# A change to a kernel

A Trainium2 kernel in Tile. Each change is traced through the code before it is run; then its result is given, and at the end why.

## The inputs

From the reference program:

~~~python
D_MODEL = 2048
BATCH = 1
SEQ = 512
DEPTH = 1
D_MIX = D_MODEL
D_RNN = D_MIX // 2
RNN_BLOCKS = 16
RNN_BLOCK = D_RNN // RNN_BLOCKS
CONV_WIDTH = 4
LRU_C = 8.0
MLA_HEADS = 8
QK_NOPE = 128
QK_ROPE = 64
V_HEAD = 128
D_ATT = MLA_HEADS * V_HEAD
Q_LORA = 512
KV_LORA = 512
ROPE_THETA = 10000.0
Q_BLOCK = 128
EPS = 1e-6
IN_SPLITS = (D_RNN, D_RNN, Q_LORA, KV_LORA, QK_ROPE, D_ATT)
D_IN = D_RNN + D_RNN + Q_LORA + KV_LORA + QK_ROPE + D_ATT
ADA_SCALE = 0.5
kernel_name = "hymba_rglru_mla_adaln_layer"
_drawn_inputs = setup_inputs
def setup_inputs(seed: int = 0) -> dict:
    key = jax.random.key(seed)
    ks = jax.random.split(key, 24)
    f32 = jnp.float32
    nrm = lambda k, shape, s: jax.random.normal(k, shape, f32) * s
    gain = lambda k, n: 1.0 + 0.02 * jax.random.normal(k, (DEPTH, n), f32)
    x = jax.random.normal(ks[0], (BATCH, SEQ, D_MODEL), f32)
    c = jax.random.normal(ks[1], (BATCH, D_MODEL), f32)
    offsets = jax.random.randint(ks[2], (BATCH, 1), 0, 1024, dtype=jnp.int32)
    positions = offsets + jnp.arange(SEQ, dtype=jnp.int32)[None, :]
    u = jax.random.uniform(ks[3], (DEPTH, D_RNN), f32, 0.9, 0.999)
    sl = u ** (1.0 / LRU_C)
    lru_lambda = jnp.log(sl) - jnp.log1p(-sl)
    return {
        "x": x,
        "c": c,
        "positions": positions,
        "w_ada": nrm(ks[4], (DEPTH, D_MODEL, 3 * D_MODEL), ADA_SCALE * D_MODEL ** -0.5),
        "b_ada": nrm(ks[5], (DEPTH, 3 * D_MODEL), 0.01),
        "w_in": nrm(ks[6], (DEPTH, D_MODEL, D_IN), D_MODEL ** -0.5),
        "conv_w": nrm(ks[7], (DEPTH, CONV_WIDTH, D_RNN), CONV_WIDTH ** -0.5),
        "conv_b": nrm(ks[8], (DEPTH, D_RNN), 0.01),
        "w_rg_a": nrm(ks[9], (DEPTH, RNN_BLOCKS, RNN_BLOCK, RNN_BLOCK), RNN_BLOCK ** -0.5),
        "b_rg_a": nrm(ks[10], (DEPTH, D_RNN), 0.01),
        "w_rg_x": nrm(ks[11], (DEPTH, RNN_BLOCKS, RNN_BLOCK, RNN_BLOCK), RNN_BLOCK ** -0.5),
        "b_rg_x": nrm(ks[12], (DEPTH, D_RNN), 0.01),
        "lru_lambda": lru_lambda,
        "q_a_norm": gain(ks[13], Q_LORA),
        "w_uq": nrm(ks[14], (DEPTH, Q_LORA, MLA_HEADS * (QK_NOPE + QK_ROPE)), Q_LORA ** -0.5),
        "kv_a_norm": gain(ks[15], KV_LORA),
        "w_ukv": nrm(ks[16], (DEPTH, KV_LORA, MLA_HEADS * (QK_NOPE + V_HEAD)), KV_LORA ** -0.5),
        "q_norm_nope": gain(ks[17], QK_NOPE),
        "q_norm_rope": gain(ks[18], QK_ROPE),
        "k_norm_nope": gain(ks[19], QK_NOPE),
        "k_norm_rope": gain(ks[20], QK_ROPE),
        "w_out": nrm(ks[21], (DEPTH, D_MIX, D_MODEL), D_MIX ** -0.5),
    }
def setup_inputs(seed=0):
    import zlib
    import numpy as np
    out = dict(_drawn_inputs(seed))
    spreads = {}
    factors = {'b_ada': 5.21,
     'conv_b': 8.0,
     'b_rg_a': 200.0,
     'b_rg_x': 64.0,
     'q_a_norm': 8.0,
     'w_uq': 3.6,
     'kv_a_norm': 8.0,
     'q_norm_nope': 8.0,
     'q_norm_rope': 8.0,
     'k_norm_nope': 8.0,
     'k_norm_rope': 8.0}
    for name, (base, spread) in spreads.items():
        noise = np.random.default_rng([zlib.crc32(name.encode()), seed]).standard_normal(out[name].shape)
        drawn = base * np.exp(spread * noise) if base else spread * noise
        out[name] = __import__('jax').numpy.asarray(drawn.astype(out[name].dtype))
    for name, factor in factors.items():
        out[name] = (out[name] * factor).astype(out[name].dtype)
    return out
~~~

## The kernel

This version passes the check below. Parts that the changes do not touch are left out, as marked.

~~~python
import itertools
import math
from contextlib import ExitStack, nullcontext
import numpy as np
import concourse.bass as bass
import concourse.bacc as bacc
import concourse.tile as tile
from concourse import mybir
from concourse.bass_utils import run_bass_kernel_spmd
F32 = mybir.dt.float32
F32R = mybir.dt.float32r
BF16 = mybir.dt.bfloat16
I32 = mybir.dt.int32
AF = mybir.ActivationFunctionType
ALU = mybir.AluOpType
AX = mybir.AxisListType
P = 128
S = 512
# ... lines 19 to 25 stand in the diff
WIDE = (3, 2, 2)
# ... lines 27 to 39 stand in the diff
XSTEPS = (36, 40)
# ... lines 41 to 48 stand in the diff
QUOTA = (13, 6, 5, 6, 10)
MAGIC = 12582912.0
C_BADA, C_CW, C_CB, C_BA, C_BX, C_LAM, C_QA, C_KVA, NVEC = 0, 48, 80, 88, 96, 104, 112, 116, 120
R_QN, R_KN, R_QR, R_KR, R_IF, R_ID, R_MK, NROW = 0, 128, 256, 320, 384, 416, 544, 672
TWO_PI = 2.0 * math.pi
def _cut(v, q):
    return round(v / q) * q
P1C = _cut(TWO_PI, 2.0 ** -9)
P2C = _cut(TWO_PI - P1C, 2.0 ** -21)
P3C = TWO_PI - P1C - P2C
def _mod2pi(v):
    return v - round(v / TWO_PI) * TWO_PI
C20, C8 = _mod2pi(2.0 ** 20), _mod2pi(256.0)
C20H, C8H = _cut(C20, 2.0 ** -9), _cut(C8, 2.0 ** -9)
INV_FREQ = np.array([
    1.0, 0.7498942017555237, 0.5623413324356079, 0.4216965138912201,
    0.3162277638912201, 0.23713736236095428, 0.17782793939113617, 0.1333521455526352,
# ... lines 66 to 72 left out
def body(ctx, nc, tc, a):
    V, G, A, PE, DMA = nc.vector, nc.gpsimd, nc.scalar, nc.tensor, nc.sync
    last_tab = [None]
    def act(out, in_, func, **kw):
        return A.activation(out=out, in_=in_, func=func, **kw)
    def tab(out, in_, func, **kw):
        if last_tab[0] is None:
            i = act(out, in_, func, **kw)
        else:
            with tc.issue_after(last_tab[0]):
                i = act(out, in_, func, **kw)
        last_tab[0] = i.ins if hasattr(i, "ins") else i
        return i
    def stt(out, in0, scalar, in1, op0, op1, **kw):
        return V.scalar_tensor_tensor(out=out, in0=in0, scalar=scalar, in1=in1, op0=op0, op1=op1, **kw)
    mark = [None]
    def behind():
        return tc.issue_after(mark[0]) if mark[0] is not None else nullcontext()
    def ins_of(i):
        return i.ins if hasattr(i, "ins") else i
    def ts(o, i, s1, s2, o0, o1=None):
        if s2 is None:
            return V.tensor_scalar(out=o, in0=i, scalar1=s1, scalar2=None, op0=o0)
        return V.tensor_scalar(out=o, in0=i, scalar1=s1, scalar2=s2, op0=o0, op1=o1)
    def tt(o, x, y, op):
        return V.tensor_tensor(out=o, in0=x, in1=y, op=op)
    def split(hi, lo, src):
        act(hi, src, AF.Copy)
        return tt(lo, src, hi.bitcast(F32), ALU.subtract)
    def mm(out, lhsT, rhs, start, stop, **kw):
        return PE.matmul(out=out, lhsT=lhsT, rhs=rhs, start=start, stop=stop, **kw)
    def mm3(out, wh, wl, xh, xl, start, stop, **kw):
        mm(out, wh, xh, start, False, **kw)
        mm(out, wh, xl, False, False, **kw)
        mm(out, wl, xh, False, stop, **kw)
    def cols(i):
        return slice(i * P, (i + 1) * P)
    def mm_hi(out, wh, c0, xs, start, **kw):
        for i, (xh, xl) in enumerate(xs):
            mm(out, wh[:, cols(c0 + i)], xh, start and i == 0, False, **kw)
            mm(out, wh[:, cols(c0 + i)], xl, False, False, **kw)
    def mm_lo(out, wl, c0, xs, stop, **kw):
        for i, (xh, _) in enumerate(xs):
            last = mm(out, wl[:, cols(c0 + i)], xh, False, stop and i == len(xs) - 1, **kw)
        return last
    def mm3s(out, wh, wl, xs, start, stop):
        mm_hi(out, wh, 0, xs, start)
        mm_lo(out, wl, 0, xs, stop)
    def run(gen):
        for _ in gen:
            pass
    ctx.enter_context(tc.manual_schedule(engines={mybir.EngineType.SP}))
    cst = ctx.enter_context(tc.tile_pool(name="cst", bufs=1))
    pj = ctx.enter_context(tc.tile_pool(name="pj", bufs=1))
    big = ctx.enter_context(tc.tile_pool(name="big", bufs=1))
# ... lines 128 to 130 left out
    wpool = [[wctx.enter_context(tc.tile_pool(name=t, bufs=1)) for t in WT], 2 * S, WIDE]
    p1ctx = ExitStack()
    p1 = p1ctx.enter_context(tc.tile_pool(name="p1", bufs=1))
    cyc = {}
    def banks(**kinds):
        for kind, lst in kinds.items():
            cyc[kind] = itertools.cycle(lst)
    def bank(kind, name):
        return psp.tile([P, S], F32, tag=f"b{next(cyc[kind])}", name=name)
    banks(mm=(0, 1, 2, 3, 4, 5), aux=(6, 7))
    def pjt(n, dt=F32, name=None):
        return pj.tile([P, S], dt, tag=f"pj{n}", name=name or f"pj{n}")
    def bigt(n, name, dt=F32):
        return big.tile([P, 2, S], dt, tag=f"B{n}", name=name)
    raws = itertools.cycle((None, None, None, 16, 17))
    def wtile(tag, name, dt=F32R):
        pools, n, bufs = wpool
        i = WT.index(tag)
        return pools[i].tile([P, n], dt, tag=tag, name=name, bufs=bufs[i])
    def wraw():
        n = next(raws) if wpool[1] > S and extra_raw[0] else None
        return wtile("wraw", "wraw", F32) if n is None else bigt(n, "wraw").rearrange("p k s -> p (k s)")
    extra_raw = [True]
    wlast = [None]
    def wload(src, n, after=None):
        raw = wraw()
        DMA.dma_start(out=raw[:, :n], in_=src)
        hi, lo = wtile("whi", "whi"), wtile("wlo", "wlo")
        act(hi[:, :n], raw[:, :n], AF.Copy)
        with tc.issue_after(after) if after is not None else nullcontext():
            wlast[0] = ins_of(tt(lo[:, :n], raw[:, :n], hi[:, :n].bitcast(F32), ALU.subtract))
        return hi, lo
    NB = 18
    vec = cst.tile([P, NVEC], F32, name="vec")
    row = cst.tile([P, NROW], F32, name="row")
    pos_i = cst.tile([P, NT], I32, name="pos_i")
    ident = row[:, R_ID:R_ID + P]
    ones = cst.tile([P, P], F32, name="ones")
    mhalf = cst.tile([P, 8], F32, name="mhalf")
    mod = cst.tile([P, 48], F32, name="mod")
    modh = cst.tile([P, 48], F32, name="modh")
    rl = cst.tile([P, 2, 2, NT], F32, name="rl")
    qtab = cst.tile([P, 2, NT, 64], F32, name="qtab")
    ktab = pjt(33, F32, "ktab").rearrange("p (f i c) -> p f i c", f=2, i=NT)
    sp8 = cst.tile([P, 8], F32, name="sp8")
    nsp8 = cst.tile([P, 8], F32, name="nsp8")
    kst_h = cst.tile([P, S], F32R, name="kst_h")
    kst_l = cst.tile([P, S], F32R, name="kst_l")
    ccol = p1.tile([P, NK], F32, name="ccol")
    A.dma_start(out=ccol, in_=a["ccol"])
    c4i = bigt(6, "c4i").rearrange("p k s -> p (k s)")[0:4, :S + 4]
    A.dma_start(out=c4i, in_=a["c4i"])
    A.dma_start(out=vec, in_=a["vec"])
    c4, id4 = c4i[:, :S], c4i[:, S:]
    V.memset(ones, 1.0)
    V.memset(mhalf, -0.5)
    def rsq(out, ss, scale, n):
        G.tensor_scalar(out=out, in0=ss, scalar1=scale, scalar2=EPS, op0=ALU.mult, op1=ALU.add)
        G.tensor_tensor(out=out, in0=out, in1=mhalf[:, :n], op=ALU.pow)
    cb = p1.tile([P, 4, S], F32, name="cb")
    ch, cl = (pjt(9 + i, F32R, f"c4{n}")[0:4] for i, n in enumerate("hl"))
    sel = pjt(11, F32R, "sel")[0:4].rearrange("p (q o) -> p q o", q=4)
    junk = p1.tile([P, S], BF16, name="junk")
    V.memset(junk, 1.0)
    banks(cps=(0, 1, 2, 3), mr=(4, 5), un=(6, 4, 5, 0, 1, 2, 3), aux=(7,))
    junk_ps = bank("aux", "junk_ps")
    pe_last = [None]
    def chain(f):
        with tc.issue_after(pe_last[0]) if pe_last[0] is not None else nullcontext():
            i = f()
        pe_last[0] = ins_of(i)
        return i
    def warm(n):
        for _ in range(n):
            chain(lambda: mm(junk_ps, junk[:, :P], junk, True, True))
    xt = {}
    xn = [0]
    def xslot(name):
        n = xn[0]
        xn[0] += 1
        return pjt((36, 37, 34, 35)[n % 4], F32, name)
    def xload(k, keep=False):
        xt[k] = pjt(34 + k, F32, f"x{k}") if keep else xslot(f"x{k}")
        DMA.dma_start(out=xt[k], in_=a["x"][k])
    ttr_last = [None]
    def ttr(t, cv, j, first, last):
        with behind():
            ttr_last[0] = V.tensor_tensor_reduce(
# ... lines 219 to 233 stand in the diff
        tmp = lambda nm: rt["abcde".index(nm) // 4][:, cols("abcde".index(nm) % 4)]
        posf = cst.tile([P, NT], F32, name="posf")
        V.tensor_copy(out=posf, in_=pos_i)
        ang, nn, n2, xx, kk = tmp("a"), tmp("b"), tmp("c"), tmp("d"), tmp("e")
        for i in range(NT):
            ts(ang[:, i * 32:(i + 1) * 32], row[:, R_IF:R_IF + 32], posf[:, i:i + 1], None, ALU.mult)
        def rnd(o, i, s):
            ts(o, i, s, MAGIC, ALU.mult, ALU.add)
            ts(o, o, -MAGIC, None, ALU.add)
        def fma(o, i, s, o2):
            stt(o, i, s, o2, ALU.mult, ALU.add)
        rnd(nn, ang, 1.0 / 256.0)
        fma(ang, nn, -256.0, ang)
        rnd(n2, nn, 1.0 / 4096.0)
        fma(nn, n2, -4096.0, nn)
        ts(xx, n2, C20H, None, ALU.mult)
        fma(xx, nn, C8H, xx)
# ... lines 251 to 258 left out
        tt(xx, xx, ang, ALU.add)
# ... lines 260 to 262 left out
        ts(xx, xx, 3.1415925, -3.1415925, ALU.min, ALU.max)
        sn, cs = nn, n2
        tab(sn, xx, AF.Sin)
        tab(cs, xx, AF.Sin, scale=0.5)
        tt(cs, cs, cs, ALU.mult)
        ts(cs, cs, -2.0, 1.0, ALU.mult, ALU.add)
        sm = (128 + 64) ** -0.5
        ts(row[:, R_QN:R_QN + P], row[:, R_QN:R_QN + P], sm, None, ALU.mult)
        ts(row[:, R_QR:R_QR + 64], row[:, R_QR:R_QR + 64], sm, None, ALU.mult)
        for t, g0 in ((qtab, R_QR), (ktab, R_KR)):
            for f, sc in enumerate((cs, sn)):
                for hf in range(2):
                    gv = row[:, g0 + 32 * hf:g0 + 32 * hf + 32].rearrange("p (o c) -> p o c", o=1)
                    tt(t[:, f, :, 32 * hf:32 * hf + 32], sc.rearrange("p (i c) -> p i c", i=NT),
                       gv.broadcast_to([P, NT, 32]), ALU.mult)
    def setup_sp():
        lam = vec[:, C_LAM:C_LAM + 8]
        tmp = lambda nm: cst.tile([P, 8], F32, name="sp" + nm)
        ab, s, y, y2, acc, rc = (tmp(x) for x in "abcdef")
        ts(rc, lam, -1.0, None, ALU.mult)
        tt(ab, lam, rc, ALU.max)
        tab(s, ab, AF.Sigmoid, scale=-1.0)
        ts(rc, s, -1.0, 2.0, ALU.mult, ALU.add)
        V.reciprocal(out=rc, in_=rc)
        tt(y, s, rc, ALU.mult)
        tt(y2, y, y, ALU.mult)
        V.memset(acc, 1.0 / 17.0)
        for kx in range(7, -1, -1):
            tt(acc, acc, y2, ALU.mult)
            ts(acc, acc, 1.0 / (2 * kx + 1), None, ALU.add)
        tt(acc, acc, y, ALU.mult)
        ts(rc, lam, -1.0, 0.0, ALU.mult, ALU.max)
        ts(rc, rc, 8.0, None, ALU.mult)
# ... lines 296 to 327 stand in the diff
    V.tensor_copy(out=ch, in_=c4)
# ... lines 329 to 335 stand in the diff
    cps = [bank("cps", "cb_ps") for _ in range(4)]
    def spread(r, qs=range(4)):
        for q in qs:
            chain(lambda: mm(cps[q], sel[:, q], r, r is ch, r is cl))
    for b in range(NK):
        if b == NK // 2:
            spread(ch)
        chain(lambda: mm(mr_ps[0:1, 0:P], ccol[:, b:b + 1], m0[:, b], b == 0, b == NK - 1))
    mrow = pjt(12, F32, "mrow")[0:1, 0:P]
    V.tensor_copy(out=mrow, in_=mr_ps[0:1, 0:P])
    spread(cl, range(2))
# ... lines 347 to 444 stand in the diff
    def row_sums(n, tie=None):
        while summed[0] < n:
            row_load()
            mark[0] = wlast[0] if tie is None else tie
# ... lines 449 to 527 stand in the diff
        hl_ = wtile("whi", "wkhl")
        w3 = hl_[:, :kc * P].rearrange("p (k h c) -> p k h c", k=kc, h=2)
# ... lines 530 to 608 stand in the diff
    AL = [FREE[9 + i] for i in range(2)]
    xcn, aln = [0], [0]
    def half(tags, cnt, cache, name):
        n = cnt[0]
        cnt[0] += 1
        if n % 2 == 0:
            cache[0] = bigt(tags[(n // 2) % len(tags)], name)
        return cache[0][:, n % 2]
    xcc, alc = [None], [None]
    def tmp(name):
        return rg.tile([P, S], F32, tag="t", name=name, bufs=4)
    def rg_conv(m):
        w = lambda t: vec[:, C_CW + 8 * t + m:C_CW + 8 * t + m + 1]
        x = slot[XR + m]
        xc = half(XC, xcn, xcc, "xc")
        act(xc, x, AF.Identity, scale=w(3), bias=vec[:, C_CB + m:C_CB + m + 1])
        for s in (1, 2, 3):
            stt(xc[:, s:S], x[:, 0:S - s], w(3 - s), xc[:, s:S], ALU.mult, ALU.add)
        xs = rg.tile([P, 2, S], F32R, tag="xs", name="xs", bufs=2)
        xh, xl = xs[:, 0], xs[:, 1]
        split(xh, xl, xc)
        raw = rg.tile([P, 256], F32, tag="graw", name="graw", bufs=2)
        DMA.dma_start(out=raw, in_=a["wrg"][m])
        gh = rg.tile([P, 256], F32R, tag="gh", name="gh", bufs=2)
        gl = rg.tile([P, 256], F32R, tag="gl", name="gl", bufs=2)
        split(gh, gl, raw)
        pr = bank("aux", "pr")
        mm3(pr, gh[:, 0:P], gl[:, 0:P], xh, xl, True, True)
        pi = bank("aux", "pi")
        mm3(pi, gh[:, P:2 * P], gl[:, P:2 * P], xh, xl, True, True)
        tab(x, pr, AF.Sigmoid, bias=vec[:, C_BA + m:C_BA + m + 1])
        ig = tmp("ig")
        tab(ig, pi, AF.Sigmoid, bias=vec[:, C_BX + m:C_BX + m + 1])
        tt(xc, ig, xc, ALU.mult)
        return xc
    def rg_decay(m):
        r = slot[XR + m]
        al = half(AL, aln, alc, "al")
        tab(al, r, AF.Exp, scale=nsp8[:, m:m + 1])
        tab(r, r, AF.Tanh, scale=sp8[:, m:m + 1])
        a2 = tmp("a2")
        act(a2, al, AF.Square)
        stt(r, a2, 1.0, r, ALU.add, ALU.mult)
        return al
    def rg_scan(m, xc, al):
        r = slot[XR + m]
        tt(xc, r, xc, ALU.mult)
        V.tensor_tensor_scan(out=r, data0=al, data1=xc, initial=0.0, op0=ALU.mult, op1=ALU.add)
    def lat_stat(sq0, j, src):
        if j == 0:
            act(sq0, src, AF.Square)
            return
        sq = tmp("lsq")
        act(sq, src, AF.Square)
        tt(sq0, sq0, sq, ALU.add)
        if j == 3:
            ps = bank("aux", "lps")
            for i in range(NT):
                mm(ps[:, i:i + 1], sq0[:, i * P:(i + 1) * P], ones[:, 0:1], True, True)
            return ps
    def lat_fin(ps, which):
        ss = cst.tile([P, NT], F32, name=f"ls{which}")
        V.tensor_copy(out=ss, in_=ps[:, 0:NT])
        rsq(rl[:, which, 0, :], ss, 1.0 / 512.0, NT)
        tt(rl[:, which, 1, :], rl[:, which, 0, :], rl[:, which, 0, :], ALU.mult)
    def lat_split(hi, lo, src, gcol):
        act(hi, src, AF.Copy, scale=vec[:, gcol:gcol + 1])
        stt(lo, src, vec[:, gcol:gcol + 1], hi.bitcast(F32), ALU.mult, ALU.subtract)
# ... lines 677 to 681 left out
    def latent(m, base, which, hi, lo, gcol, cache=[None]):
# ... lines 683 to 685 left out
        lps = lat_stat(cache[0], j, slot[m])
# ... lines 687 to 704 left out
        V.tensor_reduce(out=sk, in_=q3, axis=AX.X, op=ALU.add)
# ... lines 706 to 729 left out
    banks(mm=(0, 1, 2, 3), aux=(4, 5, 6, 7))
# ... lines 731 to 751 left out
        for n0, t0 in ((7, 0), (15, 4)):
# ... lines 753 to 768 left out
    wpool[:] = [[ctx.enter_context(tc.tile_pool(name=t + "n", bufs=1)) for t in WT], S, NARROW]
    p3ctx = ExitStack()
    p3 = p3ctx.enter_context(tc.tile_pool(name="p3", bufs=1))
# ... lines 772 to 778 left out
    def produce(g):
# ... lines 780 to 784 left out
        def unit(name, n, xh, xl, fin):
            held = {}
            def piece(pb, u, ks, kn, ph):
# ... lines 788 to 790 left out
                wh, wl = held[k]
# ... lines 792 to 800 left out
            for u in range(2):
                pb = [bank("u", "u" + name) for _ in range(2)]
                ks = (0, 1, 2, 3) if u == 0 else (3, 2, 1, 0)
# ... lines 804 to 817 left out
            s = p3.tile([P, 4], F32, tag="hs", name="hs", bufs=2)
# ... lines 819 to 848 left out
        def qrope(pb, u):
            if u == 0:
                qs.append(p3.tile([P, S], F32, tag="qs", name="qs"))
# ... lines 852 to 890 left out
    def attend(g):
        kT, qT, qp, vt4 = grp[g]
        for hd in range(2):
            h = 2 * g + hd
            PT = p3.tile([P, NT, S], F32, tag="PT", name="PT")
            def block(i):
# ... lines 897 to 906 left out
                V.tensor_tensor_reduce(out=sp[:, :n], in0=sp[:, :n], in1=mask[:, S - n:], op0=ALU.add, op1=ALU.min,
                                       scale=-1.0, scalar=3e38, accum_out=nm)
# ... lines 909 to 944 left out
    def oproj(m, k0, k1, first, last, kind="oa"):
# ... lines 946 to 952 left out
        wh, wl = wload(a["wout"][m][:, k0 * P:k1 * P], (k1 - k0) * P)
        xs = [(yh[k], yl[k]) for k in range(k0, k1)]
# ... lines 955 to 972 left out
    ring.append(lambda: p3.tile([P, 2, S], F32, tag="ada3", name="ada"))
# ... lines 974 to 1001 left out
    def paced():
        st = 0
# ... lines 1004 to 1010 left out
    def fillers():
        for n, m in enumerate(MORDER[24:]):
            steps = proj_last(24 + n, "f", ((0, 4), (4, 7)))
# ... lines 1014 to 1021 left out
        at = None
# ... lines 1023 to 1062 left out
    def ticks(prod, att, n, quota):
        for f in prods:
            run(f)
# ... lines 1066 to 1068 left out
        if prod is None and att is not None:
            next(fill, None)
            done[0] += 1
        for s in range(n):
            advance()
            want = -(-8 * (s + 1) // n) if prod is not None else 0
            while pc < want:
                next(prod, None)
                pc += 1
            if att is not None:
                next(att, None)
            while done[0] < f0 + quota * (s + 1) // n:
                next(fill, None)
# ... lines 1082 to 1085 left out
    while pipe:
        advance()
        next(fill, None)
    run(fill)
    def ofin(m, ps):
        r = xo[m // 2][:, m % 2]
        for i, t in enumerate(HV if m == order[-1] else [slice(0, S)]):
            stt(r[:, t], (ps if m != order[-1] else ops[m, i])[:, t], mod[:, 32 + m:33 + m], r[:, t], ALU.mult, ALU.add)
            A.dma_start(out=a["out"][m][:, t], in_=r[:, t])
    for m in order[4 + NPRE:4 + NPRE + NPOST]:
        oproj(m, 8, 12, True, False)
        half.add(m)
    wh, wl = wload(a["wlast"], 4 * P)
    for n, m in enumerate(order):
        if n < 4:
            mm3(ops[m], wh[:, cols(n)], wl[:, cols(n)], yh[15], yl[15], False, True)
        ks = [] if n < 4 else [(15, 16)] if m in half3 else [(12, 16)] if m in half else [(8, 12), (12, 16)]
        if m not in acc and m not in half:
            ks = [(0, 4), (4, 8)] + ks
        while gated[0] < 2 * n + 2:
            gates(32)
        for k0, k1 in ks:
            gates(min(32, gated[0] + 1))
            oproj(m, k0, k1, k0 == 0 or (m in acc and k0 == 8), k1 == 16)
        if nload[0] < min(8, n // 2 + 2):
            oload()
        if m in acc:
            tt(acc[m], ops[m], acc[m], ALU.add)
            ofin(m, acc[m])
        else:
            ofin(m, ops.get(m))
    p3ctx.close()
def _layout(x, c, positions, w_ada, b_ada, w_in, conv_w, conv_b, w_rg_a, b_rg_a, w_rg_x, b_rg_x, lru_lambda,
            q_a_norm, w_uq, kv_a_norm, w_ukv, q_norm_nope, q_norm_rope, k_norm_nope, k_norm_rope, w_out):
    f = np.float32
    con = np.ascontiguousarray
    d = {}
    d["x"] = con(x[0].T).reshape(NK, P, S)
    d["xtok"] = con(x[0]).reshape(NT, P, D)
    d["c"] = con(c).reshape(4, S)
    d["c4i"] = np.concatenate([d["c"], np.eye(4, dtype=f)], axis=1)
    d["ccol"] = con(c.reshape(NK, P).T)
    d["ada0"] = con(w_ada[0].reshape(NK, P, 3, D)[:, :, 1, :P].transpose(1, 0, 2))
    d["pos"] = con(positions[0].reshape(NT, P).T)
    d["ada"] = con(w_ada[0].T).reshape(48, P, D)
    w = w_in[0]
    cols = np.concatenate([w[:, 0:2048], w[:, 2048:2560], w[:, 2560:3072], w[:, 3136:4160]], axis=1)
    c4 = cols.reshape(NK, P, 32, P)
    c4 = c4[:, :, list(MORDER)]
    def groups(k0, k1, n0, n1, G):
        t = c4[k0:k1, :, n0:n1].reshape(k1 - k0, P, (n1 - n0) // G, G, P)
# ... lines 1137 to 1154 stand in the diff
    g = np.zeros((8, P, 2, P), f)
    for m in range(8):
        for gi, wr in enumerate((w_rg_a[0], w_rg_x[0])):
            for b in range(2):
                g[m, b * 64:(b + 1) * 64, gi, b * 64:(b + 1) * 64] = wr[2 * m + b]
    d["wrg"] = g.reshape(8, P, 256)
    kv = w_ukv[0].reshape(4, P, 4, 2, 2, P)
    d["wkv"] = con(kv.transpose(2, 1, 0, 4, 3, 5)).reshape(4, P, 2048)
    uq = w_uq[0].reshape(4, P, 4, 2, 192).transpose(2, 1, 0, 3, 4)
    parts = [uq[..., 0:128].reshape(4, P, 4, 256), uq[..., 128:192].reshape(4, P, 4, 128)]
    d["wq"] = con(np.concatenate(parts, axis=-1)).reshape(4, P, 1536)
    d["wlast"] = con(w_out[0][15 * P:, NACC * P:(NACC + 4) * P])
    d["wout"] = con(w_out[0].reshape(16, P, 16, P).transpose(2, 1, 0, 3)).reshape(16, P, 2048)
    v = np.zeros((P, NVEC), f)
    v[:, 0:48] = b_ada[0].reshape(48, P).T
    v[:, C_CW:C_CW + 32] = conv_w[0].reshape(4, 8, P).transpose(2, 0, 1).reshape(P, 32)
    for col, arr in ((C_CB, conv_b), (C_BA, b_rg_a), (C_BX, b_rg_x), (C_LAM, lru_lambda)):
        v[:, col:col + 8] = arr[0].reshape(8, P).T
    for col, arr in ((C_QA, q_a_norm), (C_KVA, kv_a_norm)):
        v[:, col:col + 4] = arr[0].reshape(4, P).T
    d["vec"] = v
    r = np.zeros((P, NROW), f)
    for col, arr in ((R_QN, q_norm_nope), (R_KN, k_norm_nope), (R_QR, q_norm_rope), (R_KR, k_norm_rope)):
        r[:, col:col + arr.shape[1]] = arr[0][None, :]
    r[:, R_IF:R_IF + 32] = INV_FREQ[None, :]
    r[:, R_ID:R_ID + P] = np.eye(P, dtype=f)
    r[:, R_MK:R_MK + P] = np.triu(np.full((P, P), -1e30, f), 1)
    d["row"] = r
    return d
def kernel(**inputs):
# ... lines 1185 to 1193 left out
    o = np.asarray(r.results[0]["out"]).reshape(D, S)
    return np.ascontiguousarray(o.T).reshape(1, S, D)
~~~

## The check

Each version is built for the chip and then run in the instruction-level simulator with its race detector on. The run must end, and the outputs must be finite and agree with the reference within bounds. A version can fail by a data race, a semaphore race, a deadlock, NaN or inf, wrong values, a read of memory that it has not written, or a refusal by the build. The simulator fills memory that was never written with NaN and refuses most reads of bytes that still belong to an earlier tile. Tile gives a tile its slot at its first write; tiles of one tag take their slots in the order in which the code first writes them, while other ready work may be reordered; a deadlock over slots is found when the kernel is built.

## Change 1, to the kernel above

~~~diff
--- before.py
+++ after.py
@@ -19,7 +19,7 @@
 D = 2048
 NK = D // P
 NT = S // P
-CHUNKS = ((0, 2), (2, 2), (4, 5), (9, 7))
+KE, KM = 4, 9
 KRS = ((0, 4), (4, 5), (9, 7))
 EPS = 1e-6
 MLA_H = 8
@@ -27,13 +27,10 @@
 NARROW = (6, 3, 3)
 NPRE = 1
 NPOST = 2
-NU = 24
-NF = 8
-PLAN = {0: "cqq", 1: "sq", 2: "wq", 4: "q", 6: "q", 8: "wq", 10: "q"}
 NS = 8
-NRB = 6
+N1 = 16
 GROUP = (4, 2, 1, 1)
-RSTEPS = {1: 4, 2: 5, 3: 6, 4: 12, 5: 14, 6: 14, 7: 15, 8: 15}
+RS2 = {0: 8, 1: 9, 2: 11, 3: 12, 4: 13, 5: 15, 6: 16, 7: 17, 8: 17}
 MORDER = tuple(range(8)) + tuple(range(20, 24)) + tuple(range(16, 20)) + tuple(range(8, 16)) + tuple(range(24, 32))
 TK = (7, 10, 10, 10, 10)
 GSTART = 20
@@ -41,8 +38,6 @@
 P0 = 8
 SETUP = (2, 6)
 WARM = (8, 2)
-SQ_V = (1, 3, 5, 7)
-EV_V = (2, 5, 8, 17)
 NACC = 6
 GRATE = 1.1
 BANKS = dict(u=(0, 1, 3), f=(2,), sc=(4, 5), tp=(6,), op=(6,), tq=(7,), oa=(2, 3, 0, 1, 7, 4, 5, 6))
@@ -219,15 +214,6 @@
                 out=t, in0=t, in1=cv, op0=ALU.mult, op1=ALU.add, scale=1.0,
                 scalar=vec[:, C_BADA + j:C_BADA + j + 1] if first else modh[:, j:j + 1],
                 accum_out=(mod if last else modh)[:, j:j + 1])
-    def ada(j, parts=(4,)):
-        t = p1.tile([P, 4, S], F32, tag="ada", name="ada", bufs=3)
-        n0 = 0
-        for w in parts:
-            c = slice(n0, n0 + w)
-            DMA.dma_start(out=t[:, c], in_=a["ada"][j][:, n0 * S:(n0 + w) * S].rearrange("p (k s) -> p k s", k=w))
-            ttr(t[:, c], cb[:, c], j, n0 == 0, n0 + w == 4)
-            n0 += w
-            yield
     def setup_rope():
         t2 = bigt(NK - 1, "rt")
         rt = [t2[:, i] for i in range(2)]
@@ -296,32 +282,22 @@
         stt(sp8, acc, 16.0, rc, ALU.mult, ALU.add)
         ts(nsp8, sp8, -1.0, None, ALU.mult)
     ss8 = p1.tile([P, 8], F32, name="ss8")
-    sqj, sqv = (bigt(n, "sqj").rearrange("p k s -> p (k s)") for n in (15, 14))
     def xsq(n):
         i, j = n // 2, n % 2
-        t = bigt((2, 3, 8, 9, 10, 11, 12, 13)[n], "xtok").rearrange("p k s -> p (k s)")
+        t = bigt((4, 5, 7, 8, 13, 14)[n % 6], "xtok").rearrange("p k s -> p (k s)")
         DMA.dma_start(out=t, in_=a["xtok"][i][:, j * 1024:(j + 1) * 1024])
-        s = ss8[:, j * 4 + i:j * 4 + i + 1]
-        if n in SQ_V:
-            with behind():
-                V.tensor_tensor_reduce(out=sqv, in0=t, in1=t, op0=ALU.mult, op1=ALU.add, scale=1.0, scalar=0.0,
-                                       accum_out=s)
-        else:
-            act(sqj, t, AF.Square, accum_out=s)
+        act(bigt(15, "sqj").rearrange("p k s -> p (k s)"), t, AF.Square, accum_out=ss8[:, j * 4 + i:j * 4 + i + 1])
     hh, hl = {}, {}
-    KT0 = CHUNKS[0][1]
     XR, GR, QC, KVC, GA, KR = 0, 8, 16, 20, 24, 32
-    wu = [pjt(24 + i, F32, "wu") for i in range(NF // 4)]
-    def wu_load(n):
-        DMA.dma_start(out=wu[n], in_=a["winu"][n])
+    wu = bigt(0, "wu")[:, 0]
+    x0t, xst = bigt(1, "x0"), bigt(2, "xs0")
     m0 = p1.tile([P, 4, S], F32, tag="ada", name="m0", bufs=3).rearrange("p k s -> p (k s)")
     m0 = m0.rearrange("p (b f) -> p b f", b=NK)
     for q in range(2):
         DMA.dma_start(out=m0[:, 8 * q:8 * q + 8], in_=a["ada0"][:, 8 * q:8 * q + 8])
-    xt[0] = pjt(30, F32, "x0")
+    xt[0] = x0t[:, 0]
     DMA.dma_start(out=xt[0], in_=a["x"][0])
-    for n in range(NF // 4):
-        wu_load(n)
+    DMA.dma_start(out=wu, in_=a["winu"])
     tab(ccol, ccol, AF.Silu)
     V.tensor_copy(out=sel, in_=id4.rearrange("p (q o) -> p q o", o=1).broadcast_to([4, 4, P]))
     tab(c4, c4, AF.Silu)
@@ -329,7 +305,7 @@
     tt(cl, c4, ch.bitcast(F32), ALU.subtract)
     tab(p1.tile([P, 1], F32, name="sqrt0"), ones[:, 0:1], AF.Sqrt)
     ts(vec[:, 16:32], vec[:, 16:32], 1.0, None, ALU.add)
-    x0b = pjt(28, F32, "x0b")
+    x0b = x0t[:, 1]
     act(x0b, xt[0], AF.Copy, scale=vec[:, 16:17])
     warm(WARM[0])
     mr_ps, m0_ps = bank("mr", "mr_ps"), bank("mr", "m0_ps")
@@ -347,98 +323,34 @@
     chain(lambda: mm(m0_ps[:, 0:1], mrow, ones[0:1, 0:1], True, True))
     spread(cl, range(2, 4))
     warm(WARM[1])
-    xs0 = pjt(31, F32, "xs0")
+    xs0 = xst[:, 0]
     mark[0] = ins_of(stt(xs0, xt[0], m0_ps[:, 0:1], x0b, ALU.mult, ALU.add))
-    xs0h, xs0l = pjt(26, F32R, "xs0h"), pjt(27, F32R, "xs0l")
-    slot = {m: pjt(m) for m in MORDER[:NU]}
-    wuw = []
-    def wuw_load(n):
-        wuw.append(wload(a["winv"][n], 8 * P))
-    def proj_raw(n):
-        ps = bank("un", "pu")
-        if n < NF:
-            chain(lambda: mm(ps, wu[n // 4][:, cols(n % 4)], xs0, True, True))
-        else:
-            wh, wl = wuw[(n - NF) // 8]
-            c = cols((n - NF) % 8)
-            chain(lambda: mm(ps, wh[:, c], xs0h, True, False))
-            chain(lambda: mm(ps, wh[:, c], xs0l, False, False))
-            chain(lambda: mm(ps, wl[:, c], xs0h, False, True))
-        with behind():
-            if n in EV_V:
-                V.tensor_copy(out=slot[MORDER[n]], in_=ps)
+    eh = {}
+    def early(k):
+        t = bigt(9 + k, f"e{k}", F32R)
+        eh[k] = t[:, 0], t[:, 1]
+    early(0)
+    split(*eh[0], xs0)
+    with behind():
+        for q in range(4):
+            if q % 2:
+                V.tensor_copy(out=cb[:, q], in_=cps[q])
             else:
-                act(slot[MORDER[n]], ps, AF.Copy)
-    xsteps = iter(range(8))
-    for n in range(NU - NRB):
-        for what in PLAN.get(n, ()):
-            if what == "q":
-                xsq(next(xsteps))
-            elif what == "w":
-                wuw_load(len(wuw))
-            elif what == "c":
-                with behind():
-                    for q in range(4):
-                        if q % 2:
-                            V.tensor_copy(out=cb[:, q], in_=cps[q])
-                        else:
-                            act(cb[:, q], cps[q], AF.Copy)
-            else:
-                with behind():
-                    split(xs0h, xs0l, xs0)
-        proj_raw(n)
-    DMA.dma_start(out=ident, in_=a["row"][:, R_ID:R_ID + P])
-    shift0 = ada(0, (3, 1))
-    vx, yx, tx, rx = (p1.tile([P, NT], F32, name=n) for n in ("vx", "yx", "tx", "rx"))
-    tt(vx, ss8[:, 0:4], ss8[:, 4:8], ALU.add)
-    ts(vx, vx, 1.0 / D, EPS, ALU.mult, ALU.add)
-    V.reciprocal(out=tx, in_=vx)
-    tab(yx, tx, AF.Sqrt)
-    tt(tx, yx, yx, ALU.mult)
-    stt(tx, tx, -0.5, vx, ALU.mult, ALU.mult)
-    stt(rx, tx, 1.5, yx, ALU.add, ALU.mult)
-    ix = p1.tile([P, NT], F32, name="ix")
-    mark[0] = ins_of(tt(ix, vx, rx, ALU.mult))
-    def spread_col(ps, col):
-        for i in range(NT):
-            chain(lambda: mm(ps[:, cols(i)], col[:, i:i + 1].broadcast_to([P, P]), ident, True, True))
-    ib_ps = bank("aux", "ib_ps")
-    spread_col(ib_ps, ix)
-    run(shift0)
-    ib = bigt(7, "ib")[:, 0]
-    rb = p1.tile([P, S], F32, name="rb")
-    for n in range(NU - NRB, NU):
-        proj_raw(n)
-    act(ib, ib_ps, AF.Copy)
-    KZ = sum(CHUNKS[1])
+                act(cb[:, q], cps[q], AF.Copy)
+        tt(mod[:, 16:17], m0_ps[:, 0:1], vec[:, 16:17], ALU.add)
     def make_h(k):
-        if 0 < k < KT0:
-            yield from ada(16 + k, (2, 2))
-            yield from ada(k, (2, 2))
         x, sc, sh = xt[k], mod[:, 16 + k:17 + k], mod[:, k:k + 1]
         t = bigt(k, f"h{k}", F32R)
         hh[k], hl[k] = t[:, 0], t[:, 1]
-        if k < KZ:
-            if k:
-                act(x, x, AF.Copy, scale=sc)
-                stt(x, ib, sh, x, ALU.mult, ALU.add)
-            else:
-                stt(x, ib_ps, sh, xs0, ALU.mult, ALU.add)
-            act(hh[k], x, AF.Copy)
-            i = tt(hl[k], x, hh[k].bitcast(F32), ALU.subtract)
-            if k < KT0:
-                mark[0] = wlast[0] = ins_of(i)
-        else:
-            stt(x, x, sc, rb, ALU.mult, ALU.mult)
-            act(hh[k], x, AF.Identity, bias=sh)
-            stt(hl[k], x, sh, hh[k].bitcast(F32), ALU.add, ALU.subtract)
-        yield
-    rows = [f + k for k in range(KT0, NK) for f in (16, 0)]
+        stt(x, x, sc, rb, ALU.mult, ALU.mult)
+        act(hh[k], x, AF.Identity, bias=sh)
+        stt(hl[k], x, sh, hh[k].bitcast(F32), ALU.add, ALU.subtract)
+    rows = [16 + k for k in range(1, KE)] + list(range(KE)) + [f + k for k in range(KE, NK) for f in (16, 0)]
     tiles, loaded, summed = [], [0], [0]
     def row_load():
         j = rows[loaded[0]]
-        if j >= 16:
-            xload(j - 16)
+        if j < KE or j >= 16:
+            xload(j % 16)
         tiles.append(p1.tile([P, 4, S], F32, tag="ada", name="ada", bufs=3))
         DMA.dma_start(out=tiles[-1], in_=a["ada"][j].rearrange("p (k s) -> p k s", k=4))
         loaded[0] += 1
@@ -449,79 +361,73 @@
             j = rows[summed[0]]
             ttr(tiles.pop(0), cb, j, True, True)
             summed[0] += 1
-            if j < 16:
-                run(make_h(j))
-    NCH = len(CHUNKS)
-    slot.update({m: pjt(m) for m in range(33) if m not in slot})
-    def evac(ci, m, ps):
-        if ci == 0:
-            act(slot[m], ps, AF.Copy)
-        else:
-            tt(slot[m], ps, slot[m], ALU.add)
-    def hs(ci):
-        k0, kc = CHUNKS[ci]
-        return [(hh[k], hl[k]) for k in range(k0, k0 + kc)]
-    def kept(ci, m, p):
-        if ci == 2:
-            tt(p, slot[m], rb, ALU.mult)
-        elif ci:
-            act(p, slot[m], AF.Copy)
-    def store(ci, m, p):
-        n = MORDER.index(m)
-        if ci == 2 and n < NU:
-            act(slot[m], p, AF.Identity, bias=b0[:, n:n + 1])
-        else:
-            act(slot[m], p, AF.Copy)
-    def proj_group(ci, ms, src, ks):
-        kc = len(ks)
-        xs = [(hh[k], hl[k]) for k in ks]
+            if 16 < j < 16 + KE:
+                k = j - 16
+                early(k)
+                act(eh[k][0], xt[k], AF.Copy, scale=mod[:, j:j + 1])
+                stt(eh[k][1], xt[k], mod[:, j:j + 1], eh[k][0].bitcast(F32), ALU.mult, ALU.subtract)
+            elif j < 16:
+                make_h(j)
+    slot = {m: pjt(m) for m in range(33)}
+    banks(mm=(6, 4, 5, 7, 0, 1, 2, 3))
+    def hs(k0, k1):
+        return [(hh[k], hl[k]) for k in range(k0, k1)]
+    def preload(m, p):
+        tt(p, slot[m], rb, ALU.mult)
+    def store(m, p):
+        act(slot[m], p, AF.Copy)
+    def group(ms, parts, again=False):
         ps = [bank("mm", "pp") for _ in ms]
-        for m, p in zip(ms, ps):
-            kept(ci, m, p)
-        kw = dict(skip_group_check=ci > 0)
-        wh, wl = wload(src, len(ms) * kc * P)
-        for i, p in enumerate(ps):
-            mm_hi(p, wh, i * kc, xs, not ci, **kw)
-        for i, m in enumerate(ms):
-            mm_lo(ps[i], wl, i * kc, xs, True, **kw)
-            store(ci, m, ps[i])
-    def proj_stream(ci, ms, src, ks, ahead):
+        if again:
+            for m, p in zip(ms, ps):
+                preload(m, p)
+        kw = dict(skip_group_check=again)
+        for n, (src, xs) in enumerate(parts):
+            kc, end = len(xs), n == len(parts) - 1
+            wh, wl = wload(src, len(ms) * kc * P)
+            for i, p in enumerate(ps):
+                mm_hi(p, wh, i * kc, xs, not again and n == 0, **kw)
+            for i, m in enumerate(ms):
+                mm_lo(ps[i], wl, i * kc, xs, end, **kw)
+                if end:
+                    store(m, ps[i])
+    def stream(ms, src, ks, xs, ahead):
         ps = [bank("mm", "pp") for _ in ms]
-        for m, p in zip(ms, ps):
-            kept(ci, m, p)
-        kw = dict(skip_group_check=ci > 0)
         tail = [None]
         for j, k in enumerate(ks):
             tie = wlast[0]
-            if not ci:
-                ahead(k)
-            x, end = [(hh[k], hl[k])], j == len(ks) - 1
+            x, end = [xs[k]], j == len(ks) - 1
             for n in range(len(ms) // 4):
-                wh, wl = wload(src[j, n], 4 * P, None if k else mark[0])
                 q = range(4 * n, 4 * n + 4)
+                if xs is eh and not k and not n:
+                    for i in q:
+                        chain(lambda: mm(ps[i], wu[:, cols(i)], xs0, True, False))
+                    continue
+                wh, wl = wload(src[j, n], 4 * P)
                 for i in q:
                     with tc.issue_after(tail[0]) if end and tail[0] is not None else nullcontext():
-                        mm_hi(ps[i], wh, i % 4, x, not ci and j == 0, **kw)
+                        mm_hi(ps[i], wh, i % 4, x, j == 0)
                     if end:
-                        tail[0] = ins_of(mm_lo(ps[i], wl, i % 4, x, True, **kw))
-                        store(ci, ms[i], ps[i])
+                        tail[0] = ins_of(mm_lo(ps[i], wl, i % 4, x, True))
+                        store(ms[i], ps[i])
                 if not end:
                     for i in q:
-                        mm_lo(ps[i], wl, i % 4, x, False, **kw)
-            if ci:
-                ahead(k, tie)
+                        mm_lo(ps[i], wl, i % 4, x, False)
+            ahead(k, tie)
     def proj_last(n, kind, parts):
         ps = bank(kind, "pp")
-        kc = CHUNKS[LC][1]
+        m = MORDER[n]
         for k0, k1 in parts:
-            wh, wl = wload(a[f"win{LC}"][n, :, k0 * P:k1 * P], (k1 - k0) * P)
-            mm3s(ps, wh, wl, hs(LC)[k0:k1], k0 == 0, k1 == kc)
-            if k1 == kc:
-                evac(LC, MORDER[n], ps)
+            wh, wl = wload(a["win3"][n, :, k0 * P:k1 * P], (k1 - k0) * P)
+            mm3s(ps, wh, wl, hs(KM + k0, KM + k1), k0 == 0, KM + k1 == NK)
+            if KM + k1 == NK:
+                if n < N1:
+                    stt(slot[m], ps, b0[:, n:n + 1], slot[m], ALU.add, ALU.add)
+                else:
+                    tt(slot[m], ps, slot[m], ALU.add)
             yield
     def proj_kr(ci):
         k0, kc = KRS[ci]
-        xs = [(hh[k], hl[k]) for k in range(k0, k0 + kc)]
         ps = bank("mm", "pk")
         raw = wraw()
         DMA.dma_start(out=raw[:, :kc * 64], in_=a[f"wkr{ci}"])
@@ -530,79 +436,97 @@
         r3 = raw[:, :kc * 64].rearrange("p (k c) -> p k c", k=kc)
         act(w3[:, :, 0], r3, AF.Copy)
         tt(w3[:, :, 1], r3, w3[:, :, 0].bitcast(F32), ALU.subtract)
-        if ci == 1:
-            tt(slot[KR], slot[KR], rb, ALU.mult)
-        for i, (h, l) in enumerate(xs):
+        for i, (h, l) in enumerate(hs(k0, k0 + kc)):
             mm(ps, hl_[:, cols(i)], h, i == 0, False)
             mm(ps, hl_[:, cols(i)], l, False, i == kc - 1)
-        evac(ci, KR, ps)
-    NCH = len(CHUNKS)
-    LC = NCH - 1
-    def first_ahead(k):
+        if ci:
+            tt(slot[KR], ps, slot[KR], ALU.add)
+        else:
+            act(slot[KR], ps, AF.Copy)
+    def spread_col(ps, i, col):
+        mm(ps[:, cols(i)], col.broadcast_to([P, P]), ident, not i, i == NT - 1, skip_group_check=True)
+    rb = p1.tile([P, S], F32, name="rb")
+    b0 = p1.tile([P, N1], F32, name="b0")
+    def root():
+        vx, yx, tx, rx = (p1.tile([P, NT], F32, name=n) for n in ("vx", "yx", "tx", "rx"))
+        tt(vx, ss8[:, 0:4], ss8[:, 4:8], ALU.add)
+        ts(vx, vx, 1.0 / D, EPS, ALU.mult, ALU.add)
+        V.reciprocal(out=tx, in_=vx)
+        tab(yx, tx, AF.Sqrt)
+        tt(tx, yx, yx, ALU.mult)
+        stt(tx, tx, -0.5, vx, ALU.mult, ALU.mult)
+        stt(rx, tx, 1.5, yx, ALU.add, ALU.mult)
+        ps = bank("mm", "rb_ps")
+        for i in range(NT):
+            spread_col(ps, i, rx[:, i:i + 1])
+        act(rb, ps, AF.Copy)
+    def bias(n):
+        t = bigt(13 + n % 2, "w0t")
+        DMA.dma_start(out=t, in_=a["w0t"][n].rearrange("p (k s) -> p k s", k=2))
+        with tc.issue_after(wlast[0]):
+            for i in range(2):
+                V.tensor_tensor_reduce(out=t[:, i], in0=t[:, i], in1=shrow, op0=ALU.mult, op1=ALU.add,
+                                       scale=1.0, scalar=0.0, accum_out=b0[:, 2 * n + i:2 * n + i + 1])
+    nsq = [0]
+    def squares(n):
+        while nsq[0] < min(8, n):
+            xsq(nsq[0])
+            nsq[0] += 1
+            if nsq[0] == 8:
+                root()
+    def ahead1(k, tie):
+        row_sums(min(k + 1, 3), tie)
         if k:
-            xload(k)
-            run(make_h(k))
-    run(make_h(0))
-    sh_ps = bank("un", "sh_ps")
-    chain(lambda: mm(sh_ps[:, 0:P], mod[:, 0:1].broadcast_to([P, P]), ident, True, True))
-    shrow = p1.tile([P, P], F32, name="shrow")
-    act(shrow, sh_ps[:, 0:P], AF.Copy)
-    banks(mm=(0, 1, 2, 3, 4, 5, 6, 7))
-    proj_stream(0, MORDER[NU:NU + NS], a["wins0"], (0, 1), first_ahead)
-    row_sums(1)
-    b0 = p1.tile([P, NU], F32, name="b0")
-    row_sums(2)
-    with behind():
-        V.reciprocal(out=rb, in_=ib)
-    def bias0():
-        for n0 in range(0, NU, 8):
-            n1 = min(NU, n0 + 8)
-            t = bigt(13 + n0 // 8, "w0t").rearrange("p k s -> p (k s)")
-            DMA.dma_start(out=t[:, :(n1 - n0) * P], in_=a["w0t"][:, n0 * P:n1 * P])
-            with behind():
-                for n in range(n0, n1):
-                    c = cols(n - n0)
-                    V.tensor_tensor_reduce(out=t[:, c], in0=t[:, c], in1=shrow, op0=ALU.mult, op1=ALU.add,
-                                           scale=1.0, scalar=0.0, accum_out=b0[:, n:n + 1])
-            yield
-    def ahead(k, tie):
-        row_sums(RSTEPS[k], tie)
-        if k >= 5:
-            next(bias, None)
-    bias = bias0()
-    ks = tuple(range(1, sum(CHUNKS[1])))
-    proj_stream(1, MORDER[:NS], a["wins1"], ks, ahead)
-    steps = [(MORDER[NS + 2 * g:NS + 2 * g + 2], a["win1a"][g], ks) for g in range((NU - NS) // 2)]
-    steps += [(MORDER[NU + 2 * g:NU + 2 * g + 2], a["win1"][g], ks[1:]) for g in range((32 - NU) // 2)]
-    n0, n1 = summed[0], 12
-    for g, st in enumerate(steps):
-        proj_group(1, *st)
-        row_sums(n0 + (n1 - n0) * (g + 1) // len(steps))
-        if g == len(steps) // 2:
-            proj_kr(0)
-    DMA.dma_start(out=row[:, :R_ID], in_=a["row"][:, :R_ID])
-    DMA.dma_start(out=row[:, R_MK:], in_=a["row"][:, R_MK:])
-    DMA.dma_start(out=pos_i, in_=a["pos"])
-    ks = tuple(range(CHUNKS[2][0], sum(CHUNKS[2])))
-    proj_stream(2, MORDER[:NS], a["wins2"], ks, ahead)
-    n0, n1 = summed[0], 2 * (NK - KT0)
-    for g in range(32 - NS):
-        if g == 12:
-            proj_kr(1)
+            squares(k)
+    stream(MORDER[:NS], a["winsa"], range(KE), eh, ahead1)
+    DMA.dma_start(out=ident, in_=a["row"][:, R_ID:R_ID + P])
+    es = [eh[k] for k in range(KE)]
+    ng = (N1 - NS) // 2
+    for g in range(ng):
+        squares(3 + 3 * (g + 1))
+        group(MORDER[NS + 2 * g:NS + 2 * g + 2], [(a["wina"][g], es)])
+        if nsq[0] == 8:
+            row_sums(3 + 2 * (g - 1))
+    def ahead2(k, tie):
+        row_sums(RS2[k], tie)
+    class late(dict):
+        def __missing__(self, k):
+            return hh[k], hl[k]
+    stream(MORDER[N1:N1 + NS], a["winsb"], range(KM), late(), ahead2)
+    n0 = summed[0]
+    steps = [(MORDER[n:n + 1], n - N1 - NS, False) for n in range(N1 + NS, 32)]
+    steps += [(MORDER[n:n + 1], n, True) for n in range(N1)]
+    for g, (ms, n, again) in enumerate(steps):
         if g == SETUP[0]:
             with tc.issue_after(wlast[0]):
                 setup_sp()
         if g == SETUP[1]:
             with tc.issue_after(wlast[0]):
                 setup_rope()
-        proj_group(2, MORDER[NS + g:NS + g + 1], a["win2"][g], ks)
-        if g < 31 - NS:
-            row_sums(n0 + (n1 - n0) * (g + 1) // (31 - NS))
+        if again:
+            group(ms, [(a["winc"][n], hs(KE, KM))], True)
+        else:
+            group(ms, [(a["winf"][n, :, :KE * P], hs(0, KE)), (a["winf"][n, :, KE * P:], hs(KE, KM))])
+        if g == 0:
+            proj_kr(0)
+            DMA.dma_start(out=row[:, :R_ID], in_=a["row"][:, :R_ID])
+            DMA.dma_start(out=row[:, R_MK:], in_=a["row"][:, R_MK:])
+            DMA.dma_start(out=pos_i, in_=a["pos"])
+        if g == 2:
+            ps, shrow = bank("mm", "sh_ps"), bigt(15, "shrow")[:, 0]
+            for i in range(KE):
+                spread_col(ps, i, mod[:, i:i + 1])
+            act(shrow, ps, AF.Copy)
+        if g == 4:
+            proj_kr(1)
+        if 6 <= g < 6 + N1 // 2:
+            bias(g - 6)
+        row_sums(n0 + (len(rows) - n0) * (g + 1) // len(steps))
     p1ctx.close()
     extra_raw[0] = False
     rgctx = ExitStack()
     rg = rgctx.enter_context(tc.tile_pool(name="rg", bufs=1))
-    LK0 = CHUNKS[-1][0]
+    LK0 = KM
     FREE = list(range(LK0)) + list(range(16, NB))
     kvt = [bigt(FREE[i], f"kvt{i}", F32R) for i in range(5)]
     XC = [FREE[5 + i] for i in range(4)]
@@ -1137,18 +1061,14 @@
         return con(t.transpose(2, 1, 3, 0, 4)).reshape((n1 - n0) // G, P, G * (k1 - k0) * P)
     def pieces(k0, k1, n0, n1):
         return con(c4[k0:k1, :, n0:n1].reshape(k1 - k0, P, (n1 - n0) // 4, 4 * P).transpose(0, 2, 1, 3))
-    d["winu"] = pieces(0, 1, 0, NF)[0]
-    d["winv"] = pieces(0, 1, NF, NU)[0].reshape(2, -1, P, 4 * P).transpose(0, 2, 1, 3).reshape(2, P, -1)
-    d["w0t"] = con(c4[0, :, :NU].transpose(2, 1, 0)).reshape(P, NU * P)
-    d["wins0"] = pieces(0, 2, NU, NU + NS)
-    kn = sum(CHUNKS[1])
-    d["wins1"] = pieces(1, kn, 0, NS)
-    d["win1a"] = groups(1, kn, NS, NU, 2)
-    d["win1"] = groups(2, kn, NU, 32, 2)
-    k0, k1 = CHUNKS[2][0], sum(CHUNKS[2])
-    d["wins2"] = pieces(k0, k1, 0, NS)
-    d["win2"] = groups(k0, k1, NS, 32, 1)
-    d["win3"] = groups(CHUNKS[3][0], NK, 0, 32, 1)
+    d["winu"] = pieces(0, 1, 0, 4)[0, 0]
+    d["winsa"] = pieces(0, KE, 0, NS)
+    d["wina"] = groups(0, KE, NS, N1, 2)
+    d["winsb"] = pieces(0, KM, N1, N1 + NS)
+    d["winf"] = groups(0, KM, N1 + NS, 32, 1)
+    d["winc"] = groups(KE, KM, 0, N1, 1)
+    d["win3"] = groups(KM, NK, 0, 32, 1)
+    d["w0t"] = con(c4[:KE, :, :N1].reshape(KE * P, N1 // 2, 2, P).transpose(1, 3, 2, 0)).reshape(N1 // 2, P, -1)
     kr4 = w[:, 3072:3136].reshape(NK, P, 64)
     for ci, (k0, kc) in enumerate(KRS):
         d[f"wkr{ci}"] = con(kr4[k0:k0 + kc].transpose(1, 0, 2)).reshape(P, kc * 64)
~~~

### Trace

1. The hunks in order.
 - Constants: `CHUNKS`, `NU`, `PLAN` and `RSTEPS` give way to `KE, KM = 4, 9`, `N1 = 16` and `RS2`.
 - `ada` is gone, and `xsq` runs on ScalarE over tags B4, 5, 7, 8, 13, 14 with junk in B15.
 - `wu`, `x0t` and `xst` move to B0, B1 and B2. `early(k)` uses B9 to B12.
 - `make_h` has one form, and `rows` is reordered.
 - `stream`, `group`, `proj_last`, `proj_kr`, `root` and `bias` are new or changed. `rb` and `b0` are `p1` tiles.
 - The step loop adds `shrow` in B15. The layout gives `winu`, `winsa`, `wina`, `winsb`, `winf`, `winc` and `w0t`.

2. Algebra. For the first 16 outputs, chunks 0..3 sum W·(x·sc). `preload` multiplies by `rb`, chunks 4..8 add full h, and `proj_last` adds chunks 9..15 and `b0`. The missing term is W·shift over k<4. `bias` forms it from `w0t[n]`, viewed as [128, 2, 512], times `shrow`, whose columns 128i.. hold shift chunk i. The two agree, two outputs per call over eight calls.

3. First stream. Does `eh[k]` exist in time? `ahead1(0)` sums row 17 and makes `eh[1]`, `ahead1(1)` makes `eh[2]`, `ahead1(2)` makes `eh[3]`. At k=0, n=0, four FP32 matmuls use `wu` and `xs0` with start True. The n=1 half uses `eh[0]`, written by `split`. `winu` is `pieces(0, 1, 0, 4)[0, 0]`, [128, 512], which matches `wu`. Each bank gets its stop at k=3. Closed.

4. Row order. `rows` is 17, 18, 19, 0, 1, 2, 3, then 20, 4, 21, 5 and so on: 3+4+24 = 31. Row 16 comes from `m0`, with `tt(mod[:, 16:17], ...)`. Groups g=2 and g=3 reach 5 and 7, giving h0..h3. `squares(9)` at g=1 caps at 8 and runs `root`, so `rb` precedes the first `make_h`. In `RS2`, 9 after k=1 gives h4, 11 gives h5, 13 after k=4 gives h6, 15 after k=5 gives h7, 17 after k=7 gives h8. Each precedes its use; `late` looks it up lazily.

5. PSUM in `spread_col`. Only i=0 has `start`. The Trainium skill's PSUM page says `first_mm` clears the whole bank in the written quadrants, so the three disjoint column blocks overwrite with bits clear. `ident` is loaded before `root`. The operands are ready together and the coded order puts i=0 first. The form matches the page's first idiom for groups sharing a bank.

6. Weight widths. `wina`: 2·4·128 = 1024, equal to 2S. `winf` splits into 512 and 640; `winc` is 640. They fit. `p1` replaces small tiles with small tiles, so no space sum is needed.

7. B tags. h0..h2 wait for `wu`, `x0t` and `xs0`, all finished in the first stream. h4, h5, h7 and h8 follow the last `xsq`. h9 to h12 follow the last read of `eh`, in group g=3. `bias` covers g=6..13 on B13/B14; h13 needs summed 27, which 17 + 14(g+1)//24 reaches at g=17. No overlap.

8. B15. `shrow` is written at g=2 and read by `bias` at g=6..13. Yet `setup_rope` at g=6 (`SETUP = (2, 6)`) takes `bigt(NK - 1, "rt")`, also B15, before `bias(0)` in code. Does that stall for ever? `rt` must wait for the last `shrow` read, in `bias(7)`. Those reads need `w0t` on SP and `wlast` of g=13; no printed line there consumes `rt`, `qtab` or `ktab`, and the printed part of `setup_rope` issues no SP DMA. The rope work can slide back. This is fragile, though no cycle is shown.

9. Lifetime of `b0`. It is `p1.tile([P, N1], F32, name="b0")`. Its readers are in `proj_last`: `stt(slot[m], ps, b0[:, n:n + 1], slot[m], ALU.add, ALU.add)` for n<16. No call of `proj_last` stands before `p1ctx.close()`; the last-chunk sums for n<16 belong to the recurrence phase after it. The old code read `b0` in `store(ci=2)`, inside `p1`. So the new reads outlive their pool.

10. Who takes those bytes? Right after the close, `rg` opens with tags `t`, `xs`, `graw`, `gh` and `gl`. They come to 8+8+2+2+2 = 22 KiB, plus left-out ones. In `p1`, `cb` 8 KiB, `junk` 1 KiB, `ada` 24 KiB and `rb` 2 KiB precede `b0`. Whether an `rg` tile lands on `b0` itself depends on placement and left-out tags.

11. How is the conflict ordered? A release depends on all accessors of its tile, late `b0` readers included. An `rg` tile that needs the space waits for the readers up to n=15. SP is under `manual_schedule`, so its DMAs keep code order. `rg_conv(0)` issues `DMA.dma_start(out=raw, in_=a["wrg"][m])` into `graw`; in a phase interleaving `proj_last` and `rg_conv`, the `wload` DMAs of later `proj_last` calls stand behind it. The exact interleaving is in lines left out. Then `graw` waits for the release of `p1`, the release waits for the `stt` at n=15, that waits for its weights, and those wait behind `graw`: a cycle over slots.

12. Alternative outcomes. If the close frees the bytes regardless, the late `stt` reads bytes outside its tile's life, a bad read. If no `rg` tile meets `b0` and nothing objects, the value survives.

13. `proj_kr`: chunk 0 is written by ScalarE copy, chunk 1 added. Both use full h, so no `rb` scaling is due. `KRS` matches `hs(k0, k0 + kc)`. Closed.

14. Weighing. The arithmetic, bank flags and row schedule hold. The B15 overlap is risky but has an escape. The leading fault is `b0` used after `p1ctx.close()`. With releases tied to all accessors and SP in code order, the likeliest form is a slot deadlock at build; a bad read is the next likeliest. A pass needs the cycle of step 11 not to close.

Verdict before the run: it deadlocks (chance of passing: 27 in 100).

### Result

The version deadlocked.

~~~text
DeadlockException: Deadlock detected!
Tile ada_4577 (needed by I-4578, InstDMACopy from kernel.py::902) is waiting for a slot of tag 'B12' of pool 'big' (bufs=1); all of that tag's slots are held by h12_1679.
Tile ada_4579 (needed by I-4580, InstDMACopy from kernel.py::902) is waiting for a slot of tag 'B13' of pool 'big' (bufs=1); all of that tag's slots are held by h13_1787.
If the tiles on a line above must be live at the same time, raise bufs= for their tag or give some of them another tag.
  line 1110, in kernel: with tile.TileContext(nc, schedule_with_timeline_sim=True) as tc:
~~~

## Trying a fix

Steps 9 and 11 found it: `b0` outlives `p1`. In the message `ada_4577` and `ada_4579` only wait for `h12_1679` and `h13_1787`, which unfinished `proj_last` reads likely hold. `b0` needs lasting bytes; the `modh` columns below 32, now unwritten in print, cost no space.

~~~diff
--- before.py
+++ after.py
@@ -447,5 +447,5 @@
         mm(ps[:, cols(i)], col.broadcast_to([P, P]), ident, not i, i == NT - 1, skip_group_check=True)
     rb = p1.tile([P, S], F32, name="rb")
-    b0 = p1.tile([P, N1], F32, name="b0")
+    b0 = modh[:, 0:N1]
     def root():
         vx, yx, tx, rx = (p1.tile([P, NT], F32, name=n) for n in ("vx", "yx", "tx", "rx"))
~~~

`modh` lies in `cst`, so the late `stt` reads no longer hold bytes of `p1`, and the pools opened afterwards need not wait for them. `row_sums` passes first and last as True and writes only `mod`; the gate rows likely use columns 32 to 47. No space is added. The left-out interleaving could still hide another wait, such as one behind `shrow` in B15, and numerical agreement has not yet been shown. Chance of passing: 77 in 100.

The patched version passed the check.

The run confirms that `b0` in `p1` was the fault: one changed line lets the build finish and the outputs agree, though the patched version was not run on a chip. It cures the fault and gives up no part of the change. That `proj_last` reads held the two slots, and that gate rows use only columns 32 to 47 of `modh`, are guesses at left-out lines. A separate tile in `cst` is another possible mend, at the cost of a little space.

## Why change 1 failed

In Tile, a tile's release depends on all its accessors, so the bytes of `b0` in `p1` are not free for a later pool's tile until the last read of `b0`. Such a wait alone is no deadlock: some of the late reads likely stood behind work that waited for bytes of `p1`, and that chain runs through lines left out. Before the change `store` read `b0` in chunk 2, ahead of `p1ctx.close()`, so no read was left for a later phase. `modh` lies in `cst`, which is entered on `ctx` and outlives the reads.

On a chip. The build stops while the instructions are being ordered, so no program exists and nothing reaches a chip.

The trace in hindsight. The forecast of a deadlock was right. Step 9 decided it, and step 11 supplied the waiting. Steps 9, 10 and 11 lean on left-out lines: the calls of `proj_last`, the placement of `rg` tiles, and the interleaving. The `graw` link in step 11 remains a guess, since the message names only `ada` tiles and their holders. The bad read of step 12 did not come. The overlap of `shrow` and `rt` on B15 in step 8 stands unchanged in the patched version, which passed, so it does not block the build. The bank flags of step 5 and the row schedule of step 4 held in that run too.

To carry over. When a change moves a use of a tile to a later place in the code, check that the pool holding the tile is still open there, because in Tile a late use holds back the release of bytes that a later pool's tiles may wait for.
